# Rescheduling the per-slot side work, the log-gate chain, the second Hyena order against the GLA output norm, and the FFN input waits in a five-engine raw-semaphore encoder kernel

A Trainium2 kernel in raw Bass, reviewed for correctness before it was run.

## The reference

~~~python
import math
import jax
import jax.numpy as jnp
from jax import lax
import numpy as np
D_MODEL = 1024
BATCH = 1
SEQ = 256
DEPTH = 2
DEC_BATCH = 1
DEC_SEQ = 256
PAST_LEN = 128
GLA_HEADS = 4
GLA_DK = 64
GLA_DV = 128
GLA_KW = GLA_HEADS * GLA_DK
GLA_WIDTH = GLA_HEADS * GLA_DV
GLA_GATE_RANK = 16
GLA_GATE_TEMP = 16.0
GLA_CHUNK = 64
HY_WIDTH = D_MODEL - GLA_WIDTH
HY_ORDER = 2
HY_DIRS = 2
HY_SHORT = 3
HY_BANDS = 8
HY_EMB = 1 + 2 * HY_BANDS
HY_FFN = 64
HY_N_FILT = HY_ORDER * HY_DIRS * HY_WIDTH
HY_FAST_DECAY = 0.3
HY_SLOW_DECAY = 1.5
HY_DECAY_TARGET = 1e-2
D_FF = -(-8 * D_MODEL // (3 * 256)) * 256
NORM_EPS = 1e-6
IN_SIZES = (GLA_KW, GLA_KW, GLA_WIDTH, GLA_WIDTH, 2 * GLA_GATE_RANK, (HY_ORDER + 1) * HY_WIDTH)
IN_WIDTH = sum(IN_SIZES)
kernel_name = "hybrid_gla_hyena_encoder"
def rmsnorm(x, w):
    xf = x.astype(jnp.float32)
    y = xf * lax.rsqrt(jnp.mean(xf * xf, axis=-1, keepdims=True) + NORM_EPS)
    return (y * w.astype(jnp.float32)).astype(x.dtype)
def gla_chunk_scan(q, k, v, g):
    B, H, T, DK = q.shape
    DV = v.shape[-1]
    C = GLA_CHUNK
    NC = T // C
    def chunks(a):
        return jnp.moveaxis(a.reshape(B, H, NC, C, a.shape[-1]), 2, 0)
    qc, kc, vc, gc = chunks(q), chunks(k), chunks(v), chunks(g)
    bc = jnp.cumsum(gc, axis=-2)
    lower = jnp.tril(jnp.ones((C, C), dtype=bool))[:, :, None]
    def step(S, inp):
        qi, ki, vi, bi = inp
        o_inter = jnp.einsum('bhik,bhkv->bhiv', qi * jnp.exp(bi), S)
        diff = jnp.where(lower, bi[:, :, :, None, :] - bi[:, :, None, :, :], -jnp.inf)
        A = jnp.einsum('bhik,bhjk,bhijk->bhij', qi, ki, jnp.exp(diff))
        o = o_inter + jnp.einsum('bhij,bhjv->bhiv', A, vi)
        b_last = bi[:, :, -1:, :]
        S = jnp.exp(b_last[:, :, 0, :, None]) * S + jnp.einsum(
            'bhjk,bhjv->bhkv', ki * jnp.exp(b_last - bi), vi)
        return S, o
    S0 = jnp.zeros((B, H, DK, DV), jnp.float32)
    _, o = lax.scan(step, S0, (qc, kc, vc, bc))
    return jnp.moveaxis(o, 0, 2).reshape(B, H, T, DV)
def gla_group(q, k, v, r, g_lr, wg_f, bg_f, wg_b, bg_b, norm_w):
    B, T, _ = q.shape
    def heads(a, d):
        return a.reshape(B, T, GLA_HEADS, d).transpose(0, 2, 1, 3).astype(jnp.float32)
    qh = heads(q, GLA_DK) * (GLA_DK ** -0.5)
    kh = heads(k, GLA_DK)
    vh = heads(v, GLA_DV)
    lr_f, lr_b = jnp.split(g_lr, 2, axis=-1)
    def log_gate(z, w, b):
        return jax.nn.log_sigmoid(heads(z @ w + b, GLA_DK)) / GLA_GATE_TEMP
    g_f = log_gate(lr_f, wg_f, bg_f)
    g_b = log_gate(lr_b, wg_b, bg_b)
    rev = lambda a: jnp.flip(a, axis=2)
    o = gla_chunk_scan(qh, kh, vh, g_f) + rev(gla_chunk_scan(rev(qh), rev(kh), rev(vh), rev(g_b)))
    o = rmsnorm(o.transpose(0, 2, 1, 3), norm_w)
    return o.reshape(B, T, GLA_WIDTH).astype(r.dtype) * jax.nn.silu(r)
def short_conv_centred(u, w, b):
    T = u.shape[1]
    up = jnp.pad(u, ((0, 0), (1, 1), (0, 0)))
    return up[:, :T] * w[0] + up[:, 1:T + 1] * w[1] + up[:, 2:] * w[2] + b
def hyena_filters(L, w1, b1, freq1, w2, b2, freq2, w3):
    t = jnp.linspace(0.0, 1.0, L, dtype=jnp.float32)[:, None]
    pos_w = (2.0 * math.pi / L) * jnp.arange(L, dtype=jnp.float32)[:, None]
    bands = jnp.linspace(1e-4, HY_BANDS - 1.0, HY_BANDS, dtype=jnp.float32)
    feats = jnp.concatenate([t, jnp.cos(bands * pos_w), -jnp.sin(bands * pos_w)], axis=-1)
    feats = feats.astype(w1.dtype)
    hid = jnp.sin(freq1 * (feats @ w1 + b1))
    hid = jnp.sin(freq2 * (hid @ w2 + b2))
    filt = (hid @ w3).astype(jnp.float32).reshape(L, HY_ORDER, HY_DIRS, HY_WIDTH)
    max_decay = math.log(HY_DECAY_TARGET) / HY_FAST_DECAY
    min_decay = math.log(HY_DECAY_TARGET) / HY_SLOW_DECAY
    deltas = jnp.abs(jnp.linspace(min_decay, max_decay, HY_WIDTH, dtype=jnp.float32))
    filt = filt * jnp.exp(-t * deltas)[:, None, None, :]
    fwd, bwd = filt[:, :, 0], filt[:, :, 1]
    kern = jnp.concatenate([fwd, jnp.zeros_like(fwd[:1]), jnp.flip(bwd[1:], axis=0)], axis=0)
    return jnp.fft.rfft(kern, axis=0)
def fft_long_conv(u, k_freq, d):
    L = u.shape[1]
    uf = u.astype(jnp.float32)
    y = jnp.fft.irfft(jnp.fft.rfft(uf, n=2 * L, axis=1) * k_freq, n=2 * L, axis=1)[:, :L]
    return (y + uf * d.astype(jnp.float32)).astype(u.dtype)
def hyena_group(u, conv_w, conv_b, w1, b1, freq1, w2, b2, freq2, w3, skip, norm_w):
    u = short_conv_centred(u, conv_w, conv_b)
    v, x1, x2 = jnp.split(u, HY_ORDER + 1, axis=-1)
    k_freq = hyena_filters(u.shape[1], w1, b1, freq1, w2, b2, freq2, w3)
    z = x1 * fft_long_conv(v, k_freq[:, 0], skip[0])
    z = x2 * fft_long_conv(z, k_freq[:, 1], skip[1])
    return rmsnorm(z, norm_w)
def encoder_layer(x, norm_mix, w_in, gla_wg_f, gla_bg_f, gla_wg_b, gla_bg_b, gla_norm,
                  hy_conv_w, hy_conv_b, hy_w1, hy_b1, hy_freq1, hy_w2, hy_b2, hy_freq2, hy_w3,
                  hy_skip, hy_norm, w_out, norm_ffn, w_gate, w_up, w_down):
    h = rmsnorm(x, norm_mix)
    proj = jnp.einsum('btd,de->bte', h, w_in)
    q, k, v, r, g_lr, hy_in = jnp.split(proj, np.cumsum(IN_SIZES)[:-1].tolist(), axis=-1)
    o_gla = gla_group(q, k, v, r, g_lr, gla_wg_f, gla_bg_f, gla_wg_b, gla_bg_b, gla_norm)
    o_hy = hyena_group(hy_in, hy_conv_w, hy_conv_b, hy_w1, hy_b1, hy_freq1, hy_w2, hy_b2,
                       hy_freq2, hy_w3, hy_skip, hy_norm)
    x = x + jnp.einsum('bte,ed->btd', jnp.concatenate([o_gla, o_hy], axis=-1), w_out)
    h = rmsnorm(x, norm_ffn)
    ff = jax.nn.silu(h @ w_gate) * (h @ w_up)
    return x + ff @ w_down
def encoder_trunk(x, weights, norm_final):
    for layer in range(DEPTH):
        x = encoder_layer(x, *[w[layer] for w in weights])
    return rmsnorm(x, norm_final)
def setup_inputs(seed: int = 0) -> dict:
    key = jax.random.key(seed)
    keys = jax.random.split(key, 26)
    def nrm(i, shape, scale):
        return scale * jax.random.normal(keys[i], shape, jnp.float32)
    L = DEPTH
    return {
        'x_prompt': nrm(0, (BATCH, SEQ, D_MODEL), 1.0),
        'x_sample': nrm(1, (DEC_BATCH, DEC_SEQ, D_MODEL), 1.0),
        'norm_mix': 1.0 + nrm(2, (L, D_MODEL), 0.02),
        'w_in': nrm(3, (L, D_MODEL, IN_WIDTH), D_MODEL ** -0.5),
        'gla_wg_f': nrm(4, (L, GLA_GATE_RANK, GLA_KW), GLA_GATE_RANK ** -0.5),
        'gla_bg_f': nrm(5, (L, GLA_KW), 0.1),
        'gla_wg_b': nrm(6, (L, GLA_GATE_RANK, GLA_KW), GLA_GATE_RANK ** -0.5),
        'gla_bg_b': nrm(7, (L, GLA_KW), 0.1),
        'gla_norm': 1.0 + nrm(8, (L, GLA_DV), 0.02),
        'hy_conv_w': nrm(9, (L, HY_SHORT, (HY_ORDER + 1) * HY_WIDTH), 0.5),
        'hy_conv_b': nrm(10, (L, (HY_ORDER + 1) * HY_WIDTH), 0.02),
        'hy_w1': nrm(11, (L, HY_EMB, HY_FFN), HY_EMB ** -0.5),
        'hy_b1': nrm(12, (L, HY_FFN), 0.1),
        'hy_freq1': 1.0 + nrm(13, (L, HY_FFN), 0.02),
        'hy_w2': nrm(14, (L, HY_FFN, HY_FFN), HY_FFN ** -0.5),
        'hy_b2': nrm(15, (L, HY_FFN), 0.1),
        'hy_freq2': 1.0 + nrm(16, (L, HY_FFN), 0.02),
        'hy_w3': nrm(17, (L, HY_FFN, HY_N_FILT), 0.01),
        'hy_skip': nrm(18, (L, HY_ORDER, HY_WIDTH), 0.1),
        'hy_norm': 1.0 + nrm(19, (L, HY_WIDTH), 0.02),
        'w_out': nrm(20, (L, D_MODEL, D_MODEL), D_MODEL ** -0.5),
        'norm_ffn': 1.0 + nrm(21, (L, D_MODEL), 0.02),
        'w_gate': nrm(22, (L, D_MODEL, D_FF), D_MODEL ** -0.5),
        'w_up': nrm(23, (L, D_MODEL, D_FF), D_MODEL ** -0.5),
        'w_down': nrm(24, (L, D_FF, D_MODEL), D_FF ** -0.5),
        'norm_final': 1.0 + nrm(25, (D_MODEL,), 0.02),
    }
def reference(x_prompt, x_sample, norm_mix, w_in, gla_wg_f, gla_bg_f, gla_wg_b, gla_bg_b,
              gla_norm, hy_conv_w, hy_conv_b, hy_w1, hy_b1, hy_freq1, hy_w2, hy_b2, hy_freq2,
              hy_w3, hy_skip, hy_norm, w_out, norm_ffn, w_gate, w_up, w_down, norm_final):
    weights = (norm_mix, w_in, gla_wg_f, gla_bg_f, gla_wg_b, gla_bg_b, gla_norm,
               hy_conv_w, hy_conv_b, hy_w1, hy_b1, hy_freq1, hy_w2, hy_b2, hy_freq2, hy_w3,
               hy_skip, hy_norm, w_out, norm_ffn, w_gate, w_up, w_down)
    y_prompt = encoder_trunk(x_prompt, weights, norm_final)
    y_sample = encoder_trunk(x_sample, weights, norm_final)
    return (y_prompt, y_sample)
_drawn_inputs = setup_inputs
def setup_inputs(seed=0):
    import zlib
    import numpy as np
    out = dict(_drawn_inputs(seed))
    spreads = {}
    factors = {'gla_bg_f': 3.488,
     'gla_bg_b': 3.5,
     'gla_norm': 5.228,
     'hy_freq1': 3.156,
     'hy_freq2': 2.682,
     'hy_norm': 2.991,
     'norm_ffn': 2.913,
     'norm_final': 2.812}
    for name, (base, spread) in spreads.items():
        noise = np.random.default_rng([zlib.crc32(name.encode()), seed]).standard_normal(out[name].shape)
        drawn = base * np.exp(spread * noise) if base else spread * noise
        out[name] = jnp.asarray(drawn.astype(out[name].dtype))
    for name, factor in factors.items():
        out[name] = (out[name] * factor).astype(out[name].dtype)
    return out
~~~

## The kernel before

This version passed the check below.

Parts that the change does not touch are left out, as marked.

~~~python
import math
from contextlib import ExitStack
import numpy as np
import concourse.bass as bass
from concourse import mybir
F32 = mybir.dt.float32
F32R = mybir.dt.float32r
U8 = mybir.dt.uint8
ALU = mybir.AluOpType
ACT = mybir.ActivationFunctionType
P = 128
D_MODEL, SEQ, NSEQ, DEPTH = 1024, 256, 2, 2
TOK = SEQ * NSEQ
HEADS, DK, DV, RANK, TEMP = 4, 64, 128, 16, 16.0
HY, ORDERS = 512, 2
EMB, FFN_HY = 17, 64
D_FF = 2816
EPS = 1e-6
KT = D_MODEL // P
FT = D_FF // P
CT = HY // P
TT = TOK // P
U_Q, U_K, U_V, U_HV, U_X1, U_X2, U_R = 0, 2, 4, 8, 12, 16, 20
U_OUT = 24
U_FFN = U_OUT + KT
U_DOWN = U_FFN + 2 * FT
UNITS = U_DOWN + FT
RING = 2
LEVELS = (128, 64, 32, 16, 8, 4, 2, 1)
MASKED = (16, 8, 4, 2, 1)
C_GLR = 0
C_NMIX = C_GLR + KT * 2 * RANK
C_NFFN = C_NMIX + KT
C_CW = C_NFFN + KT
C_CB = C_CW + 3 * 12
C_GN = C_CB + 12
C_BG = C_GN + 1
C_HN = C_BG + HEADS
# ... lines 39 to 42 left out
C_MISC = C_F2 + 1
# ... lines 44 to 46 left out
N_PAR = C_W3 + ORDERS * HY
SKIP_ROW = 64
K_ID = 0
K_FEAT = K_ID + P + P // 2
K_DFT = K_FEAT + SEQ
K_INV = K_DFT + 6 * 2 * P
K_WIN = K_INV + 4 * SEQ
N_CST = K_WIN + 2 * HY
# ... lines 55 to 60 left out
class Steps:
    def __init__(self, sem, per_layer):
        self.sem, self.per_layer, self.n = sem, per_layer, 0
    def next(self, L):
        self.n += 1
        return L * self.per_layer + self.n
def build(nc, x_d, units_d, par_d, cst_d, mask_d, fin_d, y_d):
    with ExitStack() as ctx:
# ... lines 69 to 77 left out
        def sem(name):
            return ctx.enter_context(nc.semaphore(name))
# ... lines 80 to 123 left out
        mask_f = xx.rearrange("p r t -> p (r t)")[:, 0:2 * len(MASKED) * P]
        ab = dd.rearrange("p (t k) c -> p t k c", t=2)
        u_tok = dd
        spec = (g2, xx)
        prod = pre_t[:, 0:4 * HY].rearrange("p (r c) -> p r c", r=4)
        o_rstd = v_tok.rearrange("p h t c -> p h (t c)")
        u_seq = u.rearrange("p c (s t) -> p c s t", s=NSEQ)
        ident = cst[:, K_ID:K_ID + P]
# ... lines 132 to 137 left out
        ps = ctx.enter_context(nc.psum_tensor("ps", [P, 8, TOK], F32))
        s_x, s_cst = sem("s_x"), sem("s_cst")
        s_ones, s_pre0 = sem("s_ones"), sem("s_pre0")
        s_y = sem("s_y")
        raw = [Signal(sem(f"s_raw{j}"), 16 * UNITS // RING) for j in range(RING)]
        parl = Signal(sem("s_par"), 16)
        hi = Signal(sem("s_hi"), UNITS)
        lo = Signal(sem("s_lo"), UNITS, RING)
        unit = Signal(sem("s_unit"), UNITS, RING)
        res = Signal(sem("s_res"), 2 * KT, 1)
        sqd = Signal(sem("s_sqd"), 24)
        stat = Signal(sem("s_stat"), 24, 2)
        inv_ms = Signal(sem("s_inv_ms"), 7)
        rms = Signal(sem("s_rms"), 7)
        normed = Signal(sem("s_normed"), 24, 1)
        ahi = Signal(sem("s_ahi"), 24)
        alo = Signal(sem("s_alo"), 24, 2)
        glrw = Signal(sem("s_glrw"), 2)
        glrw2 = Signal(sem("s_glrw2"), 1)
        glrp = Signal(sem("s_glrp"), 1)
        glrt = Signal(sem("s_glrt"), 1)
        net = Signal(sem("s_net"), 2)
        turned = Signal(sem("s_turned"), 2)
# ... lines 161 to 163 left out
        abw = Signal(sem("s_abw"), 8)
        kfp = Signal(sem("s_kfp"), 10)
        kfc = Signal(sem("s_kfc"), 10)
        zp = Signal(sem("s_zp"), 4)
        zabs = Signal(sem("s_zabs"), 4)
        zln = Signal(sem("s_zln"), 4)
        zmin = Signal(sem("s_zmin"), 4)
        scan = Signal(sem("s_scan"), 4)
# ... lines 172 to 189 left out
        prd = Signal(sem("s_prd"), 8)
        yfd = Signal(sem("s_yfd"), 8)
        invp = Signal(sem("s_invp"), 8)
        gated = Signal(sem("s_gated"), 8)
        gate = Signal(sem("s_gate"), FT, 2)
        hidn = Signal(sem("s_hidn"), FT, 2)
        hhi = Signal(sem("s_hhi"), FT)
        hlo = Signal(sem("s_hlo"), FT, 2)
        down = Signal(sem("s_down"), KT)
        dve = Steps(sem("s_dve"), 37)
        acs = Steps(sem("s_acs"), 8)
        def lvl(h, l):
            return h * len(LEVELS) + l
        def first(h):
            return 5 + 5 * h
        def head_pair(slot):
            h, p = divmod(slot - first(0), 5)
            return (h, p) if 0 <= h < HEADS and p < 4 else None
        block = ctx.enter_context(nc.Block())
        @block.sync
        def _(sp):
            sp.dma_start(cst[:, :], cst_d).then_inc(s_cst, 16)
            sp.dma_start(x_t[:, :], x_d).then_inc(s_x, 16)
            sp.dma_start(mask_f, mask_d).then_inc(s_cst, 16)
            sp.dma_start(fin[:, :], fin_d).then_inc(s_cst, 16)
            with sp.Fori(0, DEPTH) as L:
                sp.wait_ge(normed.sem, normed.at(L, 0))
                sp.dma_start(par[:, :], par_d[L]).then_inc(parl.sem, 16)
                with sp.Fori(0, UNITS // RING) as i:
                    for j in range(RING):
                        sp.wait_ge(lo.sem, L * UNITS + i * RING + (j + 1))
                        sp.dma_start(w_raw[:, j], units_d[L * UNITS + i * RING + j]).then_inc(raw[j].sem, 16)
            for kt in range(KT):
                sp.wait_ge(normed.sem, normed.at(DEPTH, kt + 1))
                sp.dma_start(y_d[:, kt, :], x[:, kt, :]).then_inc(s_y, 16)
            sp.wait_ge(s_y, 16 * KT)
        @block.scalar
        def _(act):
            def hi_unit(L, n, j, i=None, per=0):
# ... lines 229 to 231 left out
                act.wait_ge(unit.sem, L * UNITS + at + 1)
                nc.scalar.activation(w_hi[:, j], w_raw[:, j], ACT.Copy).then_inc(hi.sem, 1)
            def square(L, n, src):
                act.wait_ge(stat.sem, stat.at(L, n - 1))
                nc.scalar.activation(sq[:, n % 2], src, ACT.Square).then_inc(sqd.sem, 1)
            def root(L, n, t):
                act.wait_ge(inv_ms.sem, inv_ms.at(L, n + 1))
                nc.scalar.activation(t, t, ACT.Sqrt).then_inc(rms.sem, 1)
            def round_tile(L, n, kt, src):
                act.wait_ge(normed.sem, normed.at(L, n + 1))
                nc.scalar.activation(h_hi[:, kt], src, ACT.Copy).then_inc(ahi.sem, 1)
            def sine_of(L, n, dst, rows):
                act.wait_ge(turned.sem, turned.at(L, n + 1))
                nc.scalar.activation(dst[0:rows, :], arg[0:rows, :], ACT.Sin).then_inc(sine.sem, 1)
            def filter_copy(L, o):
                for f in range(5):
                    act.wait_ge(kfp.sem, kfp.at(L, 5 * o + f + 1))
                    nc.scalar.activation(kf[:, o, f], ps[:, 2 + f, :], ACT.Copy).then_inc(kfc.sem, 1)
            def gates(L, h):
                act.wait_ge(zp.sem, zp.at(L, h + 1))
                if h == 0:
                    act.wait_ge(kfp.sem, kfp.at(L, 10))
                nc.scalar.activation(dd[:, h], ps[:, [2, 3, 4, 5][h], :], ACT.Abs,
                                     bias=par[:, C_BG + h:C_BG + h + 1]).then_inc(zabs.sem, 1)
                act.wait_ge(zabs.sem, zabs.at(L, h + 1))
                a = acs.next(L)
                nc.scalar.activation(dd[:, h], dd[:, h], ACT.Exp, scale=-1.0).then_inc(acs.sem, 1)
                act.wait_ge(acs.sem, a)
                nc.scalar.activation(dd[:, h], dd[:, h], ACT.Ln, bias=1.0).then_inc(zln.sem, 1)
            def evacuate(L, t):
                b = ps[:, t % 2, :]
                act.wait_ge(unit.sem, unit.at(L, t + 1))
                if t < U_V:
                    scale, fwd, bwd = (DK ** -0.5, g2, g1) if t < U_K else (1.0, g1, g2)
                    for n in range(2):
                        h = 2 * (t % 2) + n
                        rows = slice(DK * n, DK * n + DK)
                        nc.scalar.activation(fwd[0:DK, h], b[rows], ACT.Copy, scale=scale)
                        last = nc.scalar.activation(bwd[DK:P, h], b[rows], ACT.Copy, scale=scale)
                    last.then_inc(evac.sem, 1)
                elif t < U_HV:
                    nc.scalar.activation(u[:, 8 + t - U_V], b, ACT.Copy).then_inc(evac.sem, 1)
                elif t < U_R:
                    c = t - U_HV
                    if t >= U_X2:
                        act.wait_ge(vtp.sem, vtp.at(L, HEADS))
                    nc.scalar.activation(u[:, c], b, ACT.Identity, bias=par[:, C_CB + c:C_CB + c + 1],
                                         scale=par[:, C_CW + 12 + c:C_CW + 13 + c]).then_inc(mid.sem, 1)
                else:
                    h = t - U_R
                    act.wait_ge(expo.sem, expo.at(L, 8 * (h + 1)))
                    nc.scalar.activation(r_t[:, h], b, ACT.Copy).then_inc(evac.sem, 1)
            def factors(L, slot):
                hp = head_pair(slot + 1)
                if hp:
                    for l in (2 * hp[1], 2 * hp[1] + 1):
                        n = lvl(hp[0], l)
                        act.wait_ge(expo.sem, expo.at(L, n + 1))
                        nc.scalar.activation(dd[:, n % 4], dd[:, n % 4], ACT.Exp,
                                             scale=1.0 / TEMP).then_inc(fact.sem, 1)
            def big_levels(L, h):
                act.wait_ge(pair.sem, pair.at(L, 4 * h + 2))
# ... lines 294 to 296 left out
                bw = ps[:, 2:4, :].rearrange("p s (k j i) -> p s k j i", k=2, j=2)
                a = acs.next(L)
                nc.scalar.activation(amat[:, 0], fw[:, :, 0], ACT.Copy)
                nc.scalar.activation(amat[:, 1, :, 0], fw[:, :, 1, 0], ACT.Copy)
                nc.scalar.activation(amat[:, 1, :, 1], bw[:, :, 1, 1], ACT.Copy).then_inc(acs.sem, 1)
                act.wait_ge(acs.sem, a)
                for rows, cols in ((slice(64, P), slice(0, 64)), (slice(32, 64), slice(0, 32)),
                                   (slice(96, P), slice(64, 96))):
                    last = nc.scalar.activation(amat[rows, 0, :, :, cols], bw[rows, :, 0, :, cols], ACT.Copy)
                last.then_inc(big.sem, 1)
            def v_copy(L, h):
                act.wait_ge(vtp.sem, vtp.at(L, h + 1))
                nc.scalar.activation(v_tok[:, h].rearrange("p t c -> p (t c)"), ps[:, 6 + h % 2, :],
                                     ACT.Copy).then_inc(vtc.sem, 1)
            def side(L, slot):
                if slot == 0:
                    act.wait_ge(glrp.sem, glrp.at(L, 1))
                    nc.scalar.activation(glr_t[0:2 * RANK, :], ps[0:2 * RANK, 6, :], ACT.Copy)\
                        .then_inc(glrt.sem, 1)
                if slot == 1:
                    filter_copy(L, 0)
                if slot == 2:
                    filter_copy(L, 1)
                if slot == 3:
                    for h in range(HEADS):
                        gates(L, h)
                factors(L, slot)
                for h in range(HEADS):
                    if slot == first(h) + 3:
                        big_levels(L, h)
                    if slot == first(h) + 6:
                        act.wait_ge(op_.sem, op_.at(L, h + 1))
                        nc.scalar.activation(o_t[:, h], ps[:, 2, :], ACT.Copy).then_inc(oc.sem, 1)
                if slot == 9:
                    v_copy(L, 0)
                    v_copy(L, 1)
                if slot == 10:
                    v_copy(L, 2)
                    v_copy(L, 3)
            def turn_copy(L, o):
                for t in range(TT):
                    act.wait_ge(utp.sem, utp.at(L, 4 * o + t + 1))
                    nc.scalar.activation(u_tok[:, t], ps[:, (0, 1, 6, 7)[t], :], ACT.Copy)\
                        .then_inc(utc.sem, 1)
            act.sem_inc(gate.sem, 2)
            act.wait_ge(s_x, 16)
            act.wait_ge(s_cst, 48)
            with act.Fori(0, DEPTH) as L:
                acs.n = 0
                hi_unit(L, 0, 0)
                hi_unit(L, 1, 1)
                act.wait_ge(parl.sem, L * 16 + 16)
                act.wait_ge(res.sem, res.at(L, 0))
                for r in range(4):
                    last = nc.scalar.activation(glr_hi[:, :, r], glr_w, ACT.Copy)
                last.then_inc(glrw.sem, 1)
                for kt in range(KT):
                    act.wait_ge(res.sem, L * 2 * KT + 1)
                    square(L, kt, x[:, kt])
                    if kt == 3:
                        sine_of(L, 0, hid1, FFN_HY)
                sine_of(L, 1, hid_a, P)
                root(L, 0, rstd[:, :])
                for kt in range(KT):
                    round_tile(L, kt, kt, nrm[:, kt % 2])
                for slot in range(U_OUT):
                    hi_unit(L, slot + RING, slot % RING)
                    evacuate(L, slot)
                    side(L, slot)
                side(L, U_OUT)
                turn_copy(L, 0)
                side(L, U_OUT + 2)
                turn_copy(L, 1)
                for h in range(HEADS):
                    act.wait_ge(oc.sem, oc.at(L, h + 1))
                    square(L, 8 + h, o_t[:, h])
                for h in range(HEADS):
                    root(L, 1 + h, o_rstd[:, h])
                act.wait_ge(evac.sem, evac.at(L, 12))
                nc.scalar.activation(r_t[:, :], r_t[:, :], ACT.Silu).then_inc(silu_r.sem, 1)
                act.wait_ge(unit.sem, unit.at(L, U_OUT))
                for h in range(HEADS):
                    round_tile(L, 8 + h, h, o_t[:, h])
                for c in range(CT):
                    act.wait_ge(gated.sem, gated.at(L, 4 + c + 1))
                    square(L, 12 + c, u[:, 8 + c])
                root(L, 5, rstd[:, :])
                for c in range(CT):
                    round_tile(L, 12 + c, 4 + c, u[:, 8 + c])
                for m in range(KT):
                    hi_unit(L, U_OUT + m + RING, m % RING)
                    act.wait_ge(res.sem, res.at(L, m + 1))
                    square(L, 16 + m, x[:, m])
                root(L, 6, rstd[:, :])
                for kt in range(KT):
                    round_tile(L, 16 + kt, kt, nrm[:, kt % 2])
                with act.Fori(0, FT // 2) as i:
                    for j in range(4):
# ... lines 395 to 400 left out
                        else:
                            act.wait_ge(hidn.sem, L * FT + i * 2 + (n + 1 + 2))
                            nc.scalar.activation(hid_hi[:, i * 2 + n, :], nrm[:, n], ACT.Copy)\
                                .then_inc(hhi.sem, 1)
                with act.Fori(0, (FT - RING) // RING) as i:
                    for j in range(RING):
                        hi_unit(L, U_DOWN + j + RING, j, i, RING)
            for kt in range(KT):
                act.wait_ge(res.sem, res.at(DEPTH, 0))
                square(DEPTH, kt, x[:, kt])
            root(DEPTH, 0, rstd[:, :])
            assert acs.n == acs.per_layer, acs.n
        @block.gpsimd
        def _(pool):
# ... lines 415 to 419 left out
            def rest_tile(L, n, kt, src):
                pool.wait_ge(ahi.sem, ahi.at(L, n + 1))
                nc.gpsimd.tensor_tensor(h_lo[:, kt], src, h_hi[:, kt].bitcast(F32),
                                        ALU.subtract).then_inc(alo.sem, 1)
            nc.gpsimd.memset(ones[:, :], 1.0).then_inc(s_ones, 1)
            pool.sem_inc(lo.sem, RING)
            pool.sem_inc(alo.sem, 2)
            pool.sem_inc(hlo.sem, 2)
            with pool.Fori(0, DEPTH) as L:
# ... lines 429 to 435 left out
                for kt in range(KT):
                    rest_tile(L, kt, kt, nrm[:, kt % 2])
                for slot in range(U_OUT):
                    lo_unit(L, slot + RING, slot % RING)
                def spectra(o):
                    for s in range(NSEQ):
                        for i in range(2):
                            n = 4 * o + 2 * s + i
                            pool.wait_ge(prd.sem, prd.at(L, n + 1))
                            re, im = spec[s][:, 2 * i], spec[s][:, 2 * i + 1]
                            nc.gpsimd.tensor_tensor(re, re, prod[:, 2 * i], ALU.subtract)
                            nc.gpsimd.tensor_tensor(im, im, prod[:, 2 * i + 1], ALU.add).then_inc(yfd.sem, 1)
                spectra(0)
                for h in range(HEADS):
                    rest_tile(L, 8 + h, h, o_t[:, h])
                spectra(1)
                for c in range(CT):
                    rest_tile(L, 12 + c, 4 + c, u[:, 8 + c])
                for m in range(KT):
                    lo_unit(L, U_OUT + m + RING, m % RING)
                for kt in range(KT):
                    rest_tile(L, 16 + kt, kt, nrm[:, kt % 2])
                with pool.Fori(0, FT // 2) as i:
                    for j in range(4):
                        lo_unit(L, U_FFN + j + RING, j % RING, i, 4)
# ... lines 461 to 470 left out
        def _(v):
            def mean_square(L, n, bank, width, t):
                a = dve.next(L)
                nc.vector.tensor_scalar(t, ps[:, bank, :], 1.0 / width, EPS, ALU.mult, ALU.add)\
                    .then_inc(dve.sem, 1)
                v.wait_ge(dve.sem, a)
                nc.vector.reciprocal(t, t).then_inc(inv_ms.sem, 1)
            def normalise(L, first_n, count, src, gain):
                for n in range(count):
                    v.wait_ge(alo.sem, alo.at(L, first_n + n - 1))
                    nc.vector.scalar_tensor_tensor(out=nrm[:, n % 2], in0=src[:, n], scalar=gain(n),
                                                   in1=rstd[:, :], op0=ALU.mult, op1=ALU.mult)\
                        .then_inc(normed.sem, 1)
            def reduce_turn(L, n, rows, bank, b, f):
# ... lines 485 to 490 left out
                nc.vector.tensor_scalar(t, ps[0:rows, bank, 0:SEQ], par[0:rows, b:b + 1], par[0:rows, f:f + 1],
                                        ALU.add, ALU.mult).then_inc(dve.sem, 1)
                v.wait_ge(dve.sem, a)
                magic = 1.5 * 2.0 ** 23
                a = dve.next(L)
                nc.vector.tensor_scalar(k, t, 1.0 / (2 * math.pi), magic, ALU.mult, ALU.add).then_inc(dve.sem, 1)
                v.wait_ge(dve.sem, a)
                a = dve.next(L)
                nc.vector.tensor_scalar(k, k, -magic, None, ALU.add).then_inc(dve.sem, 1)
                v.wait_ge(dve.sem, a)
                for c in TURN_PARTS:
                    a = dve.next(L)
                    nc.vector.scalar_tensor_tensor(out=t, in0=k, scalar=-c, in1=t, op0=ALU.mult,
                                                   op1=ALU.add).then_inc(dve.sem, 1)
                    v.wait_ge(dve.sem, a)
                nc.vector.tensor_scalar(t, t, PI_BELOW, -PI_BELOW, ALU.min, ALU.max).then_inc(turned.sem, 1)
            def window(L, o):
                for n in range(4):
                    t, k = divmod(n, 2)
                    if n == 0 and o:
                        v.wait_ge(kfp.sem, kfp.at(L, 5))
                    v.wait_ge(abp.sem, abp.at(L, 4 * o + n + 1))
                    nc.vector.tensor_tensor(ab[:, t, k], ps[:, 2 + n, :], win[:, t], ALU.mult)\
                        .then_inc(abw.sem, 1)
            def gate_sums(L, h):
                v.wait_ge(zabs.sem, zabs.at(L, h + 1))
                nc.vector.tensor_scalar(xx[:, h], ps[:, 2 + h, :], par[:, C_BG + h:C_BG + h + 1], 0.0,
                                        ALU.add, ALU.min).then_inc(zmin.sem, 1)
                v.wait_ge(zln.sem, zln.at(L, h + 1))
                v.wait_ge(zmin.sem, zmin.at(L, h + 1))
                for s in range(NSEQ):
# ... lines 522 to 550 left out
            def scaled(L, slot):
# ... lines 552 to 555 left out
                for l in (2 * p, 2 * p + 1):
# ... lines 557 to 569 left out
                    last.then_inc(xld.sem, 1)
            def put_levels(L, slot):
                hp = head_pair(slot - 2)
                if not hp or hp[1] == 0:
# ... lines 574 to 590 left out
            def short_conv(L, slot):
                t = slot
                if U_HV <= t < U_R:
# ... lines 594 to 597 left out
                    nc.vector.scalar_tensor_tensor(out=u_seq[:, c, :, 1:SEQ], in0=b[:, :, 0:SEQ - 1],
                                                   scalar=par[:, C_CW + c:C_CW + c + 1], in1=u_seq[:, c, :, 1:SEQ],
                                                   op0=ALU.mult, op1=ALU.add).then_inc(dve.sem, 1)
                    v.wait_ge(dve.sem, a)
                    nc.vector.scalar_tensor_tensor(out=u_seq[:, c, :, 0:SEQ - 1], in0=b[:, :, 1:SEQ],
                                                   scalar=par[:, C_CW + 24 + c:C_CW + 25 + c],
                                                   in1=u_seq[:, c, :, 0:SEQ - 1],
                                                   op0=ALU.mult, op1=ALU.add).then_inc(conv.sem, 1)
            def products(L, o):
                if o:
                    v.wait_ge(invp.sem, invp.at(L, 4))
                for s in range(NSEQ):
                    for i in range(2):
# ... lines 611 to 620 left out
                        nc.vector.tensor_tensor(prod[:, 2 * i + 1], ur, ki, ALU.mult)
                        nc.vector.tensor_tensor(spec[s][:, 2 * i + 1], ui, kr2, ALU.mult).then_inc(prd.sem, 1)
            def gating(L, o):
                for c in range(CT):
                    v.wait_ge(invp.sem, invp.at(L, 4 * o + c + 1))
                    z = u[:, 4 * (o + 1) + c]
                    nc.vector.tensor_tensor(z, ps[:, 2 + c, :], z, ALU.mult).then_inc(gated.sem, 1)
            def residual(L, base_n, m, bank):
                nc.vector.tensor_tensor(x[:, m], x[:, m], ps[:, bank, :], ALU.add).then_inc(res.sem, 1)
            a = nc.vector.memset(pre_t[:, :], 0.0)
            a.then_inc(s_pre0, 1)
            v.sem_inc(res.sem, 1)
            v.sem_inc(normed.sem, 1)
            v.sem_inc(hidn.sem, 2)
            v.wait_ge(s_x, 16)
            v.wait_ge(s_cst, 48)
            nc.vector.tensor_copy(mask.rearrange("p l d c -> p (l d c)"), mask_f).then_inc(s_pre0, 1)
            v.wait_ge(s_pre0, 2)
            with v.Fori(0, DEPTH) as L:
# ... lines 640 to 644 left out
                nc.vector.tensor_copy(hid_b[0:FFN_HY, :], hid_a[0:FFN_HY, :])
                a = dve.next(L)
                nc.vector.tensor_scalar(hid_b[FFN_HY:P, :], hid_a[FFN_HY:P, :], -1.0, None, ALU.mult)\
                    .then_inc(dve.sem, 1)
                v.wait_ge(dve.sem, a)
                nc.vector.memset(hid_a[FFN_HY:P, 0:1], 0.0).then_inc(hidab.sem, 1)
                v.wait_ge(stat.sem, stat.at(L, KT))
                mean_square(L, 0, 7, D_MODEL, rstd[:, :])
                v.wait_ge(rms.sem, rms.at(L, 1))
                normalise(L, 0, KT, x, lambda n: par[:, C_NMIX + n:C_NMIX + n + 1])
                window(L, 0)
                for slot in range(U_OUT):
                    if slot == 1:
                        window(L, 1)
                    if slot == 3:
                        a = dve.next(L)
                        nc.vector.memset(pre[:, :, :, 0:1], 0.0).then_inc(dve.sem, 1)
                        v.wait_ge(dve.sem, a)
                        for h in range(HEADS):
                            gate_sums(L, h)
                    exponents(L, slot)
                    scaled(L, slot)
                    short_conv(L, slot)
                    put_levels(L, slot)
                put_levels(L, U_OUT)
                put_levels(L, U_OUT + 1)
                products(L, 0)
                gating(L, 0)
                for h in range(HEADS):
                    v.wait_ge(stat.sem, stat.at(L, 8 + h + 1))
                    if h == 0:
                        v.wait_ge(op_.sem, op_.at(L, HEADS))
                    mean_square(L, 1 + h, 2 + h, DV, o_rstd[:, h])
                for h in range(HEADS):
                    v.wait_ge(rms.sem, rms.at(L, 2 + h))
                    a = dve.next(L)
                    nc.vector.scalar_tensor_tensor(out=o_t[:, h], in0=o_t[:, h], scalar=par[:, C_GN:C_GN + 1],
                                                   in1=o_rstd[:, h], op0=ALU.mult, op1=ALU.mult)\
                        .then_inc(dve.sem, 1)
                    v.wait_ge(dve.sem, a)
                    if h == 0:
                        v.wait_ge(silu_r.sem, silu_r.at(L, 1))
                    nc.vector.tensor_tensor(o_t[:, h], o_t[:, h], r_t[:, h], ALU.mult).then_inc(normed.sem, 1)
                products(L, 1)
                gating(L, 1)
                v.wait_ge(stat.sem, stat.at(L, 16))
                mean_square(L, 5, 6, HY, rstd[:, :])
                v.wait_ge(rms.sem, rms.at(L, 6))
                for c in range(CT):
                    nc.vector.scalar_tensor_tensor(out=u[:, 8 + c], in0=u[:, 8 + c],
                                                   scalar=par[:, C_HN + c:C_HN + c + 1], in1=rstd[:, :],
                                                   op0=ALU.mult, op1=ALU.mult).then_inc(normed.sem, 1)
                for m in range(KT):
                    v.wait_ge(unit.sem, unit.at(L, U_OUT + m + 1))
                    residual(L, 0, m, m % 2)
                v.wait_ge(stat.sem, stat.at(L, 24))
                mean_square(L, 6, 7, D_MODEL, rstd[:, :])
                v.wait_ge(rms.sem, rms.at(L, 7))
                normalise(L, 16, KT, x, lambda n: par[:, C_NFFN + n:C_NFFN + n + 1])
                with v.Fori(0, FT // 2) as i:
                    for n in range(2):
                        v.wait_ge(unit.sem, L * UNITS + i * 4 + (U_FFN + 2 * n + 2 + RING))
                        v.wait_ge(gate.sem, L * FT + i * 2 + (n + 1 + 2))
                        v.wait_ge(hlo.sem, L * FT + i * 2 + (n + 1))
                        nc.vector.tensor_tensor(nrm[:, n], ps[:, 2 * n + 1, :], sg[:, n], ALU.mult)\
                            .then_inc(hidn.sem, 1)
                for m in range(KT):
# ... lines 712 to 723 left out
        def _(pe):
            def passes(bank, slot, b, act_hi, act_lo, start, stop):
# ... lines 726 to 728 left out
                return nc.tensor.matmul(out, w_lo[:, slot, b], act_hi, start=False, stop=stop)
            def sum_square(L, n, bank, start, stop):
                pe.wait_ge(sqd.sem, sqd.at(L, n + 1))
                nc.tensor.matmul(ps[:, bank, :], ones[:, :], sq[:, n % 2], start=start, stop=stop)\
# ... lines 733 to 747 left out
            def filter_spectra(L, o):
                for f, (c, k) in enumerate(((DFT_C0, 0), (DFT_C1, 0), (DFT_C0N, 0), (DFT_S0, 1), (DFT_S1, 1))):
                    if f == 0:
                        pe.wait_ge(abw.sem, abw.at(L, 4 * o + 4))
                    if f == 4:
                        pe.wait_ge(glrt.sem, glrt.at(L, 1))
                    for t in range(2):
                        last = nc.tensor.matmul(ps[:, 2 + f, :], dft[:, c, t], ab[:, t, k], start=t == 0, stop=t == 1)
                    last.then_inc(kfp.sem, 1)
            def level_pair(L, h, p):
                n = lvl(h, 2 * p + 1)
# ... lines 759 to 805 left out
            def attend(L, h):
# ... lines 807 to 814 left out
                last.then_inc(op_.sem, 1)
            def side(L, slot):
                if slot == 0:
                    filter_spectra(L, 0)
# ... lines 819 to 821 left out
                if slot == 2:
                    for h in range(HEADS):
                        if h == 0:
                            pe.wait_ge(kfc.sem, kfc.at(L, 10))
                        nc.tensor.matmul(ps[:, 2 + h, :], par[0:2 * RANK, C_MISC + P * h:C_MISC + P * h + P],
                                         glr_t[0:2 * RANK, :], start=True, stop=True).then_inc(zp.sem, 1)
                if slot == 8:
                    turn_v(L, 0)
# ... lines 830 to 839 left out
            def turn_tokens(L, o):
                for t in range(TT):
                    for c in range(CT):
                        if t == 0:
# ... lines 844 to 847 left out
                            if o == 1:
                                pe.wait_ge(gated.sem, gated.at(L, c + 1))
                        last = nc.tensor.transpose(ps[:, (0, 1, 6, 7)[t], P * c:P * c + P],
                                                   u[:, 4 * o + c, P * t:P * t + P], ident)
# ... lines 852 to 874 left out
            with pe.Fori(0, DEPTH) as L:
# ... lines 876 to 887 left out
                for kt in range(KT):
                    pe.wait_ge(alo.sem, alo.at(L, kt + 1))
                    wh = glr_hi[:, kt].rearrange("p r c -> p (r c)")
                    wl = glr_lo[:, kt].rearrange("p r c -> p (r c)")
                    nc.tensor.matmul(ps[:, 6, :], wh, h_hi[:, kt], start=kt == 0, stop=False)
                    nc.tensor.matmul(ps[:, 6, :], wh, h_lo[:, kt], start=False, stop=False)
                    last = nc.tensor.matmul(ps[:, 6, :], wl, h_hi[:, kt], start=False, stop=kt == KT - 1)
                last.then_inc(glrp.sem, 1)
                for t in range(U_OUT):
                    pe.wait_ge(lo.sem, lo.at(L, t + 1))
                    if 2 <= t < U_HV + 2:
# ... lines 899 to 905 left out
                    last.then_inc(unit.sem, 1)
                    side(L, t)
                side(L, U_OUT)
                turn_tokens(L, 0)
                side(L, U_OUT + 1)
                spectrum(L, 0, 0)
                spectrum(L, 0, 1)
                pe.wait_ge(oc.sem, oc.at(L, HEADS))
                back(L, 0, 0)
                back(L, 0, 1)
                turn_tokens(L, 1)
                for h in range(HEADS):
                    sum_square(L, 8 + h, 2 + h, True, True)
                spectrum(L, 1, 0)
                spectrum(L, 1, 1)
                pe.wait_ge(inv_ms.sem, inv_ms.at(L, 5))
                back(L, 1, 0)
                back(L, 1, 1)
                pe.wait_ge(prd.sem, prd.at(L, 8))
                for m in range(2):
                    pe.wait_ge(lo.sem, lo.at(L, U_OUT + m + 1))
                    for kt in range(HEADS):
                        pe.wait_ge(alo.sem, alo.at(L, 8 + kt + 1))
                        passes(m, m, kt, h_hi[:, kt], h_lo[:, kt], kt == 0, False)
                for c in range(CT):
                    sum_square(L, 12 + c, 6, c == 0, c == CT - 1)
                for m in range(KT):
                    if m >= 2:
                        pe.wait_ge(lo.sem, lo.at(L, U_OUT + m + 1))
                        pe.wait_ge(res.sem, res.at(L, m - 1))
                    for kt in range(HEADS if m < 2 else 0, KT):
                        if m == 0:
                            pe.wait_ge(alo.sem, alo.at(L, 8 + kt + 1))
                        last = passes(m % 2, m % 2, kt, h_hi[:, kt], h_lo[:, kt], kt == 0, kt == KT - 1)
                    last.then_inc(unit.sem, 1)
                    if m:
                        sum_square(L, 16 + m - 1, 7, m == 1, False)
                sum_square(L, 16 + KT - 1, 7, False, True)
                with pe.Fori(0, FT // 2) as i:
                    for j in range(4):
                        if j == 0:
                            pe.wait_ge(alo.sem, alo.at(L, 24))
                        pe.wait_ge(lo.sem, L * UNITS + i * 4 + (U_FFN + j + 1 + RING))
                        if j % 2 == 0:
                            pe.wait_ge(gate.sem, L * FT + i * 2 + (j // 2 + 1))
                        else:
                            pe.wait_ge(hidn.sem, L * FT + i * 2 + (j // 2 + 1))
                        for kt in range(KT):
                            last = passes(j, j % 2, kt, h_hi[:, kt], h_lo[:, kt], kt == 0, kt == KT - 1)
                        last.then_inc(unit.sem, 1)
                def down_unit(f, slot, need, start, stop):
                    pe.wait_ge(lo.sem, need)
                    for m in range(KT):
                        last = passes(m, slot, m, hid_hi[:, f, :], hid_lo[:, f, :], start, stop)
                        if stop:
                            last.then_inc(down.sem, 1)
                    return last
                pe.wait_ge(hlo.sem, hlo.at(L, FT))
# ... lines 964 to 975 left out
            for kt in range(KT):
                sum_square(DEPTH, kt, 7, kt == 0, kt == KT - 1)
TURN_PARTS = (6.28125, 0.0019350051879882812, 3.019916050561733e-07)
PI_BELOW = 3.1415925
# ... lines 980 to 1054 left out
def kernel(**inputs):
# ... lines 1056 to 1069 left out
    args = [nc.dram_tensor(n, v.shape, mybir.dt.from_np(v.dtype), kind="ExternalInput").ap()
            for n, v in arrays.items()]
    y = nc.dram_tensor("out_y", (P, KT, TOK), F32, kind="ExternalOutput").ap()
# ... lines 1073 to 1077 left out
~~~

## The change

The change shortens stalls by reordering work between engines without changing the arithmetic. ScalarE and VectorE do the attention-level work of a slot before that slot's projection is evacuated, and the filter copies and gates run one slot earlier, with Abs, Exp and Ln batched over the heads. The mean square of the GLA output is split by a new `o_ms` signal, so that PSUM is released early and the second Hyena convolution runs ahead of the GLA normalisation. TensorE also starts the FFN tile by tile, as each rounded activation tile becomes ready.

~~~diff
--- before.py
+++ after.py
@@ -147,8 +147,9 @@
         res = Signal(sem("s_res"), 2 * KT, 1)
         sqd = Signal(sem("s_sqd"), 24)
         stat = Signal(sem("s_stat"), 24, 2)
         inv_ms = Signal(sem("s_inv_ms"), 7)
+        o_ms = Signal(sem("s_o_ms"), 4)
         rms = Signal(sem("s_rms"), 7)
         normed = Signal(sem("s_normed"), 24, 1)
         ahi = Signal(sem("s_ahi"), 24)
         alo = Signal(sem("s_alo"), 24, 2)
@@ -195,9 +196,9 @@
         hidn = Signal(sem("s_hidn"), FT, 2)
         hhi = Signal(sem("s_hhi"), FT)
         hlo = Signal(sem("s_hlo"), FT, 2)
         down = Signal(sem("s_down"), KT)
-        dve = Steps(sem("s_dve"), 37)
+        dve = Steps(sem("s_dve"), 33)
         acs = Steps(sem("s_acs"), 8)
         def lvl(h, l):
             return h * len(LEVELS) + l
         def first(h):
@@ -207,10 +208,10 @@
             return (h, p) if 0 <= h < HEADS and p < 4 else None
         block = ctx.enter_context(nc.Block())
         @block.sync
         def _(sp):
+            sp.dma_start(x_t[:, :], x_d).then_inc(s_x, 16)
             sp.dma_start(cst[:, :], cst_d).then_inc(s_cst, 16)
-            sp.dma_start(x_t[:, :], x_d).then_inc(s_x, 16)
             sp.dma_start(mask_f, mask_d).then_inc(s_cst, 16)
             sp.dma_start(fin[:, :], fin_d).then_inc(s_cst, 16)
             with sp.Fori(0, DEPTH) as L:
                 sp.wait_ge(normed.sem, normed.at(L, 0))
@@ -246,19 +247,21 @@
             def filter_copy(L, o):
                 for f in range(5):
                     act.wait_ge(kfp.sem, kfp.at(L, 5 * o + f + 1))
                     nc.scalar.activation(kf[:, o, f], ps[:, 2 + f, :], ACT.Copy).then_inc(kfc.sem, 1)
-            def gates(L, h):
-                act.wait_ge(zp.sem, zp.at(L, h + 1))
-                if h == 0:
-                    act.wait_ge(kfp.sem, kfp.at(L, 10))
-                nc.scalar.activation(dd[:, h], ps[:, [2, 3, 4, 5][h], :], ACT.Abs,
-                                     bias=par[:, C_BG + h:C_BG + h + 1]).then_inc(zabs.sem, 1)
-                act.wait_ge(zabs.sem, zabs.at(L, h + 1))
-                a = acs.next(L)
-                nc.scalar.activation(dd[:, h], dd[:, h], ACT.Exp, scale=-1.0).then_inc(acs.sem, 1)
-                act.wait_ge(acs.sem, a)
-                nc.scalar.activation(dd[:, h], dd[:, h], ACT.Ln, bias=1.0).then_inc(zln.sem, 1)
+            def gates(L):
+                act.wait_ge(kfp.sem, kfp.at(L, 10))
+                for h in range(HEADS):
+                    act.wait_ge(zp.sem, zp.at(L, h + 1))
+                    nc.scalar.activation(dd[:, h], ps[:, 2 + h, :], ACT.Abs,
+                                         bias=par[:, C_BG + h:C_BG + h + 1]).then_inc(zabs.sem, 1)
+                for h in range(HEADS):
+                    act.wait_ge(zabs.sem, zabs.at(L, h + 1))
+                    a = acs.next(L)
+                    nc.scalar.activation(dd[:, h], dd[:, h], ACT.Exp, scale=-1.0).then_inc(acs.sem, 1)
+                for h in range(HEADS):
+                    act.wait_ge(acs.sem, a - (HEADS - 1 - h))
+                    nc.scalar.activation(dd[:, h], dd[:, h], ACT.Ln, bias=1.0).then_inc(zln.sem, 1)
             def evacuate(L, t):
                 b = ps[:, t % 2, :]
                 act.wait_ge(unit.sem, unit.at(L, t + 1))
                 if t < U_V:
@@ -307,21 +310,9 @@
             def v_copy(L, h):
                 act.wait_ge(vtp.sem, vtp.at(L, h + 1))
                 nc.scalar.activation(v_tok[:, h].rearrange("p t c -> p (t c)"), ps[:, 6 + h % 2, :],
                                      ACT.Copy).then_inc(vtc.sem, 1)
-            def side(L, slot):
-                if slot == 0:
-                    act.wait_ge(glrp.sem, glrp.at(L, 1))
-                    nc.scalar.activation(glr_t[0:2 * RANK, :], ps[0:2 * RANK, 6, :], ACT.Copy)\
-                        .then_inc(glrt.sem, 1)
-                if slot == 1:
-                    filter_copy(L, 0)
-                if slot == 2:
-                    filter_copy(L, 1)
-                if slot == 3:
-                    for h in range(HEADS):
-                        gates(L, h)
-                factors(L, slot)
+            def before(L, slot):
                 for h in range(HEADS):
                     if slot == first(h) + 3:
                         big_levels(L, h)
                     if slot == first(h) + 6:
@@ -332,8 +323,18 @@
                     v_copy(L, 1)
                 if slot == 10:
                     v_copy(L, 2)
                     v_copy(L, 3)
+                factors(L, slot)
+            def after(L, slot):
+                if slot == 0:
+                    act.wait_ge(glrp.sem, glrp.at(L, 1))
+                    nc.scalar.activation(glr_t[0:2 * RANK, :], ps[0:2 * RANK, 6, :], ACT.Copy)\
+                        .then_inc(glrt.sem, 1)
+                if slot < 2:
+                    filter_copy(L, slot)
+                if slot == 2:
+                    gates(L)
             def turn_copy(L, o):
                 for t in range(TT):
                     act.wait_ge(utp.sem, utp.at(L, 4 * o + t + 1))
                     nc.scalar.activation(u_tok[:, t], ps[:, (0, 1, 6, 7)[t], :], ACT.Copy)\
@@ -359,28 +360,29 @@
                 root(L, 0, rstd[:, :])
                 for kt in range(KT):
                     round_tile(L, kt, kt, nrm[:, kt % 2])
                 for slot in range(U_OUT):
+                    before(L, slot)
                     hi_unit(L, slot + RING, slot % RING)
                     evacuate(L, slot)
-                    side(L, slot)
-                side(L, U_OUT)
+                    after(L, slot)
+                before(L, U_OUT)
                 turn_copy(L, 0)
-                side(L, U_OUT + 2)
+                before(L, U_OUT + 2)
                 turn_copy(L, 1)
                 for h in range(HEADS):
                     act.wait_ge(oc.sem, oc.at(L, h + 1))
                     square(L, 8 + h, o_t[:, h])
                 for h in range(HEADS):
                     root(L, 1 + h, o_rstd[:, h])
                 act.wait_ge(evac.sem, evac.at(L, 12))
                 nc.scalar.activation(r_t[:, :], r_t[:, :], ACT.Silu).then_inc(silu_r.sem, 1)
-                act.wait_ge(unit.sem, unit.at(L, U_OUT))
-                for h in range(HEADS):
-                    round_tile(L, 8 + h, h, o_t[:, h])
                 for c in range(CT):
                     act.wait_ge(gated.sem, gated.at(L, 4 + c + 1))
                     square(L, 12 + c, u[:, 8 + c])
+                act.wait_ge(unit.sem, unit.at(L, U_OUT))
+                for h in range(HEADS):
+                    round_tile(L, 8 + h, h, o_t[:, h])
                 root(L, 5, rstd[:, :])
                 for c in range(CT):
                     round_tile(L, 12 + c, 4 + c, u[:, 8 + c])
                 for m in range(KT):
@@ -445,11 +447,11 @@
                             re, im = spec[s][:, 2 * i], spec[s][:, 2 * i + 1]
                             nc.gpsimd.tensor_tensor(re, re, prod[:, 2 * i], ALU.subtract)
                             nc.gpsimd.tensor_tensor(im, im, prod[:, 2 * i + 1], ALU.add).then_inc(yfd.sem, 1)
                 spectra(0)
+                spectra(1)
                 for h in range(HEADS):
                     rest_tile(L, 8 + h, h, o_t[:, h])
-                spectra(1)
                 for c in range(CT):
                     rest_tile(L, 12 + c, 4 + c, u[:, 8 + c])
                 for m in range(KT):
                     lo_unit(L, U_OUT + m + RING, m % RING)
@@ -655,27 +657,33 @@
                 window(L, 0)
                 for slot in range(U_OUT):
                     if slot == 1:
                         window(L, 1)
-                    if slot == 3:
+                    if slot == 2:
                         a = dve.next(L)
                         nc.vector.memset(pre[:, :, :, 0:1], 0.0).then_inc(dve.sem, 1)
                         v.wait_ge(dve.sem, a)
                         for h in range(HEADS):
                             gate_sums(L, h)
+                    put_levels(L, slot)
                     exponents(L, slot)
                     scaled(L, slot)
                     short_conv(L, slot)
-                    put_levels(L, slot)
                 put_levels(L, U_OUT)
                 put_levels(L, U_OUT + 1)
                 products(L, 0)
                 gating(L, 0)
                 for h in range(HEADS):
                     v.wait_ge(stat.sem, stat.at(L, 8 + h + 1))
                     if h == 0:
                         v.wait_ge(op_.sem, op_.at(L, HEADS))
-                    mean_square(L, 1 + h, 2 + h, DV, o_rstd[:, h])
+                    nc.vector.tensor_scalar(o_rstd[:, h], ps[:, 2 + h, :], 1.0 / DV, EPS, ALU.mult, ALU.add)\
+                        .then_inc(o_ms.sem, 1)
+                products(L, 1)
+                for h in range(HEADS):
+                    v.wait_ge(o_ms.sem, o_ms.at(L, h + 1))
+                    nc.vector.reciprocal(o_rstd[:, h], o_rstd[:, h]).then_inc(inv_ms.sem, 1)
+                gating(L, 1)
                 for h in range(HEADS):
                     v.wait_ge(rms.sem, rms.at(L, 2 + h))
                     a = dve.next(L)
                     nc.vector.scalar_tensor_tensor(out=o_t[:, h], in0=o_t[:, h], scalar=par[:, C_GN:C_GN + 1],
@@ -684,10 +692,8 @@
                     v.wait_ge(dve.sem, a)
                     if h == 0:
                         v.wait_ge(silu_r.sem, silu_r.at(L, 1))
                     nc.vector.tensor_tensor(o_t[:, h], o_t[:, h], r_t[:, h], ALU.mult).then_inc(normed.sem, 1)
-                products(L, 1)
-                gating(L, 1)
                 v.wait_ge(stat.sem, stat.at(L, 16))
                 mean_square(L, 5, 6, HY, rstd[:, :])
                 v.wait_ge(rms.sem, rms.at(L, 6))
                 for c in range(CT):
@@ -917,19 +923,19 @@
                 for h in range(HEADS):
                     sum_square(L, 8 + h, 2 + h, True, True)
                 spectrum(L, 1, 0)
                 spectrum(L, 1, 1)
-                pe.wait_ge(inv_ms.sem, inv_ms.at(L, 5))
+                pe.wait_ge(o_ms.sem, o_ms.at(L, HEADS))
                 back(L, 1, 0)
                 back(L, 1, 1)
+                for c in range(CT):
+                    sum_square(L, 12 + c, 6, c == 0, c == CT - 1)
                 pe.wait_ge(prd.sem, prd.at(L, 8))
                 for m in range(2):
                     pe.wait_ge(lo.sem, lo.at(L, U_OUT + m + 1))
                     for kt in range(HEADS):
                         pe.wait_ge(alo.sem, alo.at(L, 8 + kt + 1))
                         passes(m, m, kt, h_hi[:, kt], h_lo[:, kt], kt == 0, False)
-                for c in range(CT):
-                    sum_square(L, 12 + c, 6, c == 0, c == CT - 1)
                 for m in range(KT):
                     if m >= 2:
                         pe.wait_ge(lo.sem, lo.at(L, U_OUT + m + 1))
                         pe.wait_ge(res.sem, res.at(L, m - 1))
@@ -942,16 +948,16 @@
                         sum_square(L, 16 + m - 1, 7, m == 1, False)
                 sum_square(L, 16 + KT - 1, 7, False, True)
                 with pe.Fori(0, FT // 2) as i:
                     for j in range(4):
-                        if j == 0:
-                            pe.wait_ge(alo.sem, alo.at(L, 24))
                         pe.wait_ge(lo.sem, L * UNITS + i * 4 + (U_FFN + j + 1 + RING))
                         if j % 2 == 0:
                             pe.wait_ge(gate.sem, L * FT + i * 2 + (j // 2 + 1))
                         else:
                             pe.wait_ge(hidn.sem, L * FT + i * 2 + (j // 2 + 1))
                         for kt in range(KT):
+                            if j == 0:
+                                pe.wait_ge(alo.sem, alo.at(L, 16 + kt + 1))
                             last = passes(j, j % 2, kt, h_hi[:, kt], h_lo[:, kt], kt == 0, kt == KT - 1)
                         last.then_inc(unit.sem, 1)
                 def down_unit(f, slot, need, start, stop):
                     pe.wait_ge(lo.sem, need)
~~~

## The check

The check is the build for the chip, then a run in the instruction-level simulator with its race detector on. The run must end, and the outputs must be finite and agree with the reference within bounds. The ways it can end:

A. it passes
B. a data race: two accesses to the same memory (SBUF, PSUM or DRAM) that nothing orders, a PSUM bank conflict among them
C. a semaphore race: a wait that different increments can meet, or an increment or clear that is not ordered with a wait and can change what the wait sees
D. deadlock or hang: instructions wait on each other for ever, whether the build finds the cycle, the simulator stops, or the run times out
E. NaN or inf turns up in an output or on the way
F. wrong values: finite, but they differ from the reference by more than the check allows
G. a read of memory that was never written or still holds another tile's data, or an access out of bounds
H. the build refuses the kernel: no space, an operand or instruction that the hardware rules do not allow, or a check of the builder such as low-precision accumulation
I. the chip stops the program with an error

## The review, before the run

**Step counts.** The old 37 VectorE steps are 12 (two range reductions of 6), 1 for `hid_b`, 1 + 4 + 1 + 1 mean squares, 1 memset, 12 short convolutions and 4 `o_t` scalings. The four head mean squares now signal `o_ms`, which leaves 33, as declared. ScalarE steps stay at 4 gates + 4 `big_levels` = 8. `inv_ms` still counts 1, then 2..5, then 6 and 7. `normed`, `ahi`, `alo`, `sqd` and `stat` keep their index order on every producer.

**Gates.** Abs overwrites `dd` (the `ab` view) after `kfp.at(L, 10)`. Exp waits on `zabs`. Ln waits on `a - (HEADS - 1 - h)`, which is a-3..a, the four Exp steps in order. VectorE reads bank 2+h only after `zabs(h+1)`, while ScalarE has moved to another bank. The `zp` matmuls wait only for `kfc` 10, now produced in `after(L, 1)`, so batching closes no loop. On VectorE, `gate_sums` keeps its place, because slots 2 and 3 hold no other work.

**Filter copies one slot earlier.** `after(L, 0)` releases `glrt` before it waits for `kfp` 5, and TensorE needs `glrt` at f == 4. The second spectra appear to sit in TensorE's slot 1, since the visible slot 2 branch opens with the `zp` loop.

**`before` ahead of `evacuate`.** This is the deadlock candidate. By its own waits TensorE's unit t needs ScalarE only through slot t-2, and `before(s)` waits on TensorE side(s-1) or earlier.
- `big_levels` at first+3 needs pair (h,1), inferred at TensorE slot first+2.
- The `o_t` copy at first+6 needs `attend`, inferred at first+5, which needs `put_levels(first+5)`.
- `v_copy` at 9 and 10 needs the transposes of slots 8 and 9.
- `factors(s)` needs `exponents(s)`, which precedes `short_conv(s)`, the only VectorE step there that needs `evacuate(s)`.
- `put_levels(s)` now comes first on VectorE. It needs pairs from side(s-1) and `big`, which `before(s)` does ahead of `factors`.

`factors(4)` still follows `evacuate(3)`, so `g1` and `g2` are complete before `scaled(5)`.

**Tail of the mixer.** VectorE runs `products(1)`, the reciprocals, `gating(1)`, then the `o_t` scaling. GpSimd matches, with `spectra(1)` before `rest_tile(8+h)`. ScalarE matches, with `square(12+c)` before `round_tile(8+h)`. TensorE matches, with `sum_square(12+c)` before the head passes. `square(14)` needs `stat` 13, which TensorE now supplies without waiting for `alo`. No cycle remains.

**Banks 2..5.** `back(1)` overwrites them after `o_ms.at(L, HEADS)`, which follows all four PSUM reads. The reciprocals touch only SBUF and wait on `o_ms(h+1)`.

**Bank 6, the least trusted place.** `sum_square(12)` writes it before `prd.at(L, 8)` is awaited, and the spectra may have used that bank. It waits for `sqd` 13, from a square that waits for `gated` 5. VectorE issues that gating after every product, and `invp` implies `yfd` and hence `prd` 8. The read is ordered before the write, so there is no collision of the sort the PSUM page of the Trainium skill describes.

**Buffers.** `products(1)` still waits for `invp` 4 before it reuses `prod`, `g2` and `xx`. It writes the regions `products(0)` wrote, so live `r_t` and `o_t` cannot overlap them. `o_rstd` keeps the `op_` wait. `h_hi` keeps the `unit.at(L, U_OUT)` wait.

**FFN.** Pass kt of j == 0 waits for `alo` 17+kt, which covers `h_hi[:, kt]` and `h_lo[:, kt]`. By kt 7 it has waited for 24, so `nrm` is free before unit 1 completes. Bank 0 was released by `residual(6)`, known through `sqd` 24. Later trips pass at once.

**DMA order.** `s_x` is separate, and the ScalarE and VectorE waits use the full `s_cst` 48. Arithmetic, shapes and dtypes are unchanged.

The remaining doubt lies in omitted bodies: `level_pair`, `put_levels`, `exponents` and the TensorE side schedule.

A 0.88, B 0.04, C 0.01, D 0.04, E 0.003, F 0.012, G 0.005, H 0.005, I 0.005

Forecast: A

## The result

The version passed the check.

## Which parts matter

Each of these was run through the same check:

- the change without its part at lines 921 to 954 (from `pe.wait_ge(inv_ms.sem, inv_ms.at(L, 5))`) of the kernel before: deadlocked ("DeadlockException: Deadlock detected! / simulate(): machine quiescent with 20 timeline(s) still parked — deadlock: /   core 0 I-1361: parked on SemWait { wait: SyncWait { sync_type: semaphore, id: 118, ant_name: Some("s_ahi"), wait_mode: sem_ge_reg, wait_value: None, wait_reg: Some("Pool_tmp_1358") }, receive_overhead_ns: 35 }")

## Why

**The tail of the mixer decides, and one run bears on it.** The four compute engines walk the same stretch in their own order, so the orders have to agree.

- ScalarE now issues `square(L, 12 + c, u[:, 8 + c])` for all c, then `round_tile(L, 8 + h, h, o_t[:, h])`.
- TensorE now issues `sum_square(L, 12 + c, 6, c == 0, c == CT - 1)` for all c, then the head passes that wait on `alo.at(L, 8 + kt + 1)`.
- `square` waits on `stat.at(L, n - 1)`, so it may run two squares ahead of the sums. For n = 14 it needs 13 sums, and the thirteenth is `sum_square(L, 12, ...)`.

With the change complete, that sum stands before any wait for `alo` 9, so ScalarE gets through.

The run without the TensorE part puts the old TensorE order under the new ScalarE order, and it deadlocked. The code gives this cycle:

- TensorE stands at the head passes, before `sum_square(12)`, and waits for `alo` 9 from GpSimd.
- GpSimd stands in `rest_tile(L, 8 + h, ...)`, before that `alo` increment, and waits for `ahi` 9 from ScalarE.
- ScalarE stands at `square` 14, before `round_tile(8)`, and waits for `stat` 13 from TensorE.

The printed line, a wait on `s_ahi` with a `Pool_tmp` register, fits the GpSimd leg. The part left out also held the `o_ms` wait and the FFN waits. By the code neither is needed for the cycle: VectorE raises `inv_ms` 5 after `products(L, 1)` and before `gating(L, 1)`, so the old wait would still be met. That separation is not run.

**GpSimd's order has the same weight.** `spectra(1)` now precedes `rest_tile(8 + h)`. In the old order GpSimd would wait for `ahi` 9, ScalarE for `inv_ms` 2 and VectorE, inside `products(L, 1)`, for `yfd` 5. That `yfd` comes from the spectra behind the blocked tiles. That would be a second cycle. It is not run.

**Banks 2 to 5.** `back(1)` writes them after `pe.wait_ge(o_ms.sem, o_ms.at(L, HEADS))`. The four `tensor_scalar` reads of `ps[:, 2 + h, :]` raise `o_ms`, and the later `reciprocal` works on `o_rstd` in SBUF only. Whether a smaller count would let `back` write a bank still being read depends on the waits inside `back`, whose body is left out: a wait there for `yfd` of the second order would follow `prd`, and so these reads (not run).

**Bank 6.** `sum_square(12)` no longer follows `pe.wait_ge(prd.sem, prd.at(L, 8))`. It still waits for `sqd` 13. That square waits for `gated` 5, which VectorE issues after all of `products(L, 1)`. The race detector raised nothing.

**Counts.** Four head steps moved from `dve` to `o_ms`, and `Steps(sem("s_dve"), 33)` follows. With 37 kept, trip L = 1 would wait for 37 + n while n steps bring the semaphore to 33 + n, a hang unless an assertion stopped the build first (not run). In `gates`, `a - (HEADS - 1 - h)` gives a-3 to a, the four Exp steps in issue order.

**FFN.** Pass kt of j == 0 waits for `alo.at(L, 16 + kt + 1)` before it reads `h_hi[:, kt]` and `h_lo[:, kt]`. By kt = 7 it has waited for 24, as the old line did.

**Not settled.** Only one part was left out in a run. The moves of `put_levels`, `before`, the gates and the DMA order rest on the passing run and on reading, and several bodies they depend on are left out.

## On a chip

The pass shows order and values in the simulator, not that the new schedule saves time on a chip, for which nothing is shown. The ScalarE page of the Trainium skill says Exp and its kin are piecewise cubic fits, off by up to 165 ULP as measured for exp, and the distance from the reference on silicon is not shown here.

## The review in hindsight

The forecast was right. The deciding step was the sentence "`square(14)` needs `stat` 13, which TensorE now supplies without waiting for `alo`." It rests on ScalarE leading TensorE by at most two squares, and it says that the moved `sum_square(12 + c)` breaks the dependence. By the code, that is where the run without the TensorE part locked up.

The review put its least trust in bank 6 rather than in this cycle, yet closed both.

One real gap: `o_rstd` now stays live across `products(L, 1)`, `spectra(1)` and `gating(L, 1)`. The review checked only its `op_` wait, while it did consider `r_t` and `o_t`. The printed views name `v_tok` for `o_rstd`, and `pre_t`, `g2` and `xx` for what the products write. The passing run found no conflict.

## What to carry to other kernels

When work is reordered on one engine of a kernel with hand-written semaphores, write out the order of the same stretch on every other engine and follow each wait to an increment that stands before any wait leading back. Count how far a double-buffered producer may run ahead of its consumer: here two squares of slack let 12 and 13 go, and 14 closed the cycle. A reorder that is sound as a whole can deadlock when only some of its engines are changed, so review it and revert it as one unit.
